# A change to a kernel

A Trainium2 kernel in Tile. Each change is traced through the code before it is run; then its result is given, and at the end why.

## The inputs

From the reference program:

~~~python
D_MODEL = 2048
BATCH = 1
SEQ = 256
DEPTH = 2
PLE_DIM = 256
N_EVEN = (DEPTH + 1) // 2
N_ODD = DEPTH // 2
CHUNK = 64
CONV_W = 4
EPS = 1e-6
A_DK = 128
A_WIDTH = D_MODEL // 2
A_HEADS = A_WIDTH // A_DK
A_DV = A_WIDTH // A_HEADS
A_QK = A_HEADS * A_DK
B_WIDTH = D_MODEL // 2
B_BLOCK = 128
B_BLOCKS = B_WIDTH // B_BLOCK
LRU_C = 8.0
C_DK = 128
C_DV = 256
C_WIDTH = D_MODEL
C_HEADS = C_WIDTH // C_DV
C_QK = C_HEADS * C_DK
EVEN_IN = 2 * A_QK + 2 * A_WIDTH + 2 * B_WIDTH
EVEN_MIX = A_WIDTH + B_WIDTH
ODD_IN = 2 * C_QK + 3 * C_WIDTH + 2 * C_HEADS
ODD_MIX = C_WIDTH
kernel_name = "hybrid_hgrn2_rglru_mlstm_trunk"
_drawn_inputs = setup_inputs
def setup_inputs(seed: int = 0) -> dict:
    key = jax.random.key(seed)
    ks = jax.random.split(key, 32)
    def nrm(k, shape, scale):
        return jax.random.normal(k, shape, jnp.float32) * scale
    u = jax.random.uniform(ks[12], (N_EVEN, B_WIDTH), jnp.float32, minval=0.9, maxval=0.999)
    a0 = u ** (1.0 / LRU_C)
    return {
        "x": nrm(ks[0], (BATCH, SEQ, D_MODEL), 1.0),
        "p": nrm(ks[1], (DEPTH, BATCH, SEQ, PLE_DIM), 1.0),
        "e_norm": 1.0 + nrm(ks[2], (N_EVEN, D_MODEL), 0.02),
        "e_w_in": nrm(ks[3], (N_EVEN, D_MODEL, EVEN_IN), D_MODEL ** -0.5),
        "a_lb_logits": nrm(ks[4], (N_EVEN + 1, A_QK), 0.1),
        "a_norm": 1.0 + nrm(ks[5], (N_EVEN, A_WIDTH), 0.02),
        "b_conv_w": nrm(ks[6], (N_EVEN, CONV_W, B_WIDTH), CONV_W ** -0.5),
        "b_conv_b": nrm(ks[7], (N_EVEN, B_WIDTH), 0.01),
        "b_w_r": nrm(ks[8], (N_EVEN, B_BLOCKS, B_BLOCK, B_BLOCK), B_BLOCK ** -0.5),
        "b_b_r": nrm(ks[9], (N_EVEN, B_WIDTH), 0.1),
        "b_w_i": nrm(ks[10], (N_EVEN, B_BLOCKS, B_BLOCK, B_BLOCK), B_BLOCK ** -0.5),
        "b_b_i": nrm(ks[11], (N_EVEN, B_WIDTH), 0.1),
        "b_lambda": jnp.log(a0) - jnp.log1p(-a0),
        "e_w_out": nrm(ks[13], (N_EVEN, EVEN_MIX, D_MODEL), EVEN_MIX ** -0.5),
        "o_norm": 1.0 + nrm(ks[14], (N_ODD, D_MODEL), 0.02),
        "o_w_in": nrm(ks[15], (N_ODD, D_MODEL, ODD_IN), D_MODEL ** -0.5),
        "c_conv_w": nrm(ks[16], (N_ODD, CONV_W, 2 * C_QK), CONV_W ** -0.5),
        "c_conv_b": nrm(ks[17], (N_ODD, 2 * C_QK), 0.01),
        "c_b_i": nrm(ks[18], (N_ODD, C_HEADS), 0.1),
        "c_b_f": jnp.linspace(3.0, 6.0, C_HEADS, dtype=jnp.float32)[None, :] + nrm(ks[19], (N_ODD, C_HEADS), 0.1),
        "c_norm": 1.0 + nrm(ks[20], (N_ODD, C_WIDTH), 0.02),
        "o_w_out": nrm(ks[21], (N_ODD, ODD_MIX, D_MODEL), ODD_MIX ** -0.5),
        "ple_w": nrm(ks[22], (DEPTH, PLE_DIM, D_MODEL), PLE_DIM ** -0.5),
        "ple_norm": 1.0 + nrm(ks[23], (DEPTH, D_MODEL), 0.02),
        "ple_gate_w": nrm(ks[24], (DEPTH, D_MODEL, D_MODEL), D_MODEL ** -0.5),
        "final_norm": 1.0 + nrm(ks[25], (D_MODEL,), 0.02),
    }
def setup_inputs(seed=0):
    import zlib
    import numpy as np
    out = dict(_drawn_inputs(seed))
    spreads = {}
    factors = {'e_norm': 4.76,
     'a_lb_logits': 8.0,
     'a_norm': 7.628,
     'b_conv_b': 4.057,
     'b_b_r': 8.0,
     'b_b_i': 8.0,
     'o_norm': 5.758,
     'c_conv_b': 200.0,
     'c_b_i': 64.0,
     'c_norm': 31.492,
     'ple_norm': 32.938,
     'final_norm': 20.155}
    for name, (base, spread) in spreads.items():
        noise = np.random.default_rng([zlib.crc32(name.encode()), seed]).standard_normal(out[name].shape)
        drawn = base * np.exp(spread * noise) if base else spread * noise
        out[name] = __import__('jax').numpy.asarray(drawn.astype(out[name].dtype))
    for name, factor in factors.items():
        out[name] = (out[name] * factor).astype(out[name].dtype)
    return out
~~~

## The kernel

This version passes the check below. Parts that the changes do not touch are left out, as marked.

~~~python
from contextlib import ExitStack
import numpy as np
import concourse.bacc as bacc
import concourse.bass as bass
import concourse.tile as tile
from concourse import mybir
from concourse.bass_utils import run_bass_kernel_spmd
from concourse._compat import with_exitstack
F32 = mybir.dt.float32
F32R = mybir.dt.float32r
I32 = mybir.dt.int32
U32 = mybir.dt.uint32
AF = mybir.ActivationFunctionType
ALU = mybir.AluOpType
PSUM = bass.MemoryType.PSUM
P = 128
T = 256
D = 2048
KT = D // P
EPS = 1e-6
RSQRT_MAGIC = 0x5F3759DF
ORDERS = {1: "3a5a6.2aA7b.4F.bb", 2: "3a5.2aA64.7F.bb"}
LATE = "c3a526.a7b4aAF.bb"
_PRM = [
    ("en", 16), ("on", 16),
# ... lines 26 to 37 left out
def trunk(ctx: ExitStack, tc: tile.TileContext, a, out):
    nc = tc.nc
    v, s, gp, te, sy = nc.vector, nc.scalar, nc.gpsimd, nc.tensor, nc.sync
    cp = ctx.enter_context(tc.tile_pool(name="cp", bufs=1))
    wp = ctx.enter_context(tc.tile_pool(name="wp", bufs=4))
    ap = ctx.enter_context(tc.tile_pool(name="ap", bufs=12))
    hp = ctx.enter_context(tc.tile_pool(name="hp", bufs=4))
    tp = ctx.enter_context(tc.tile_pool(name="tp", bufs=2))
    bp = ctx.enter_context(tc.tile_pool(name="bp", bufs=4))
    pm = ctx.enter_context(tc.tile_pool(name="pm", bufs=3, space=PSUM))
    px = ctx.enter_context(tc.tile_pool(name="px", bufs=3, space=PSUM))
    pst = ctx.enter_context(tc.tile_pool(name="pst", bufs=2, space=PSUM))
    dr = ctx.enter_context(tc.tile_pool(name="dr", bufs=1, space=bass.MemoryType.DRAM))
    lanes = {}
    last = {}
    def start(lane, gen):
        lanes.setdefault(lane, []).append(gen)
    def step(lane):
        q = lanes.get(lane)
        while q:
            if next(q[0], lanes) is not lanes:
                return True
            q.pop(0)
        return False
    def pump():
        with ExitStack() as behind:
            for ins in last.values():
                behind.enter_context(tc.issue_after(ins))
            for lane in list(lanes):
                step(lane)
    def drain(*which):
        for lane in which:
            while step(lane):
                pass
    prm = cp.tile([P, NPRM], F32, name="prm")
    cst = cp.tile([P, NCST], F32, name="cst")
    ones = cp.tile([P, T], F32, name="ones")
    v.memset(ones, 1.0)
    eps = cp.tile([P, 1], F32, name="eps")
# ... lines 77 to 79 left out
    for _ in range(8):
# ... lines 81 to 101 left out
    def load_weights(src, pieces=(1, 1), halves=(0, 1), rooms=None):
        parts = []
        for hf in halves:
            raw = wp.tile([P, 1024], F32, name="raw", tag="raw", bufs=5)
            hi, lo = rooms(hf) if rooms else (wp.tile([P, 1024], F32R, name=n, tag=n) for n in ("whi", "wlo"))
            n = 1024 // pieces[hf]
            for c in range(0, 1024, n):
                r, h, l = (x[:, c:c + n] for x in (raw, hi, lo))
                last["sp"] = sy.dma_start(out=r, in_=block(src, hf * 1024 + c, n)).ins
                with ExitStack() as order:
                    order.enter_context(tc.high_priority(offset=400))
                    last["act"] = s.copy(h, r).ins
                    last["dve"] = v.tensor_tensor(out=l, in0=r, in1=h.bitcast(F32), op=ALU.subtract).ins
            parts.append((hi, lo))
        return parts
    def act_pair():
        x = ap.tile([P, 1024], F32R, name="ahl", tag="ahl")
# ... lines 119 to 122 left out
        src = src.rearrange("p (k t) -> p k t", k=2)
# ... lines 124 to 126 left out
    def mm3(o, whi, wlo, x, k, first, end):
        te.matmul(o, whi, x[0][:, k], start=first, stop=False)
# ... lines 129 to 132 left out
    def project_tok(w, j, act, before=None, begun=None):
        ps = begun or [pm.tile([P, 512], F32, name="mm", tag="mm") for _ in range(2)]
        for kq in range(1 if begun else 0, 4):
            if before is not None:
                before(kq)
            quarter_tok(w, j, kq, act, ps)
        return ps
    def project_two(w, act, before):
        ps = [[pool.tile([P, 512], F32, name=name, tag=name) for _ in range(2)]
              for pool, name in ((pm, "mm"), (px, "mx"))]
        for j, kq in ((0, 0), (0, 1), (1, 0), (1, 1), (0, 2), (1, 2), (0, 3), (1, 3)):
            before(kq)
            quarter_tok(w, j, kq, act, ps[j])
            if kq == 3:
                yield ps[j]
    def chunks(w, n, act, before):
# ... lines 149 to 164 stand in the diff
        for b, hf, src in seven(w, 2, act, qs, (0,), *places(), home and home()):
            yield 2 + b, hf, src
    def quarter_tok(w, j, kq, act, ps):
        parts = load_weights(w[4 * j + kq])
        for hf in range(2):
            for kk in range(4):
                k = kq * 4 + kk
                hi, lo = parts[kk // 2]
                c = (kk % 2) * 512
                ah, al, _ = act[k // 2]
                xh, xl = (tokens(x, k % 2, hf) for x in (ah, al))
                wh, wl = hi[:, c:c + 512], lo[:, c:c + 512]
                te.matmul(ps[hf], xh, wh, start=(k == 0), stop=False, skip_group_check=True)
                te.matmul(ps[hf], xh, wl, start=False, stop=False, skip_group_check=True)
                last["pe"] = te.matmul(ps[hf], xl, wh, start=False, stop=(k == KT - 1), skip_group_check=True).ins
# ... lines 180 to 187 left out
    def product(o, stat, parts, first=False, end=False):
        n = 2 * len(parts)
        for k in range(n):
            xh, xl = (x[k] for x in stat)
            wh, wl = (x[:, (k % 2) * 512:(k % 2 + 1) * 512] for x in parts[k // 2])
            for i, (x, y) in enumerate(((xh, wh), (xh, wl), (xl, wh))):
                with ExitStack() as behind:
                    if k + i == 0:
                        behind.enter_context(tc.issue_after(last["pe"]))
                    last["pe"] = te.matmul(o, x, y, start=(first and k + i == 0), stop=(end and k == n - 1 and i == 2),
# ... lines 198 to 200 left out
    def plain(w, j, kq, act, ps, first=(False, False), end=False):
        parts = load_weights(w[4 * j + kq])
        for hf in range(2):
            product(ps[hf], stationary(act, (2 * kq, 2 * kq + 1), hf), parts, first[hf], end)
            if hf == 0:
                pump()
    def moved(qs, kq, pool, tag):
        for q, names in qs["tiles", kq]:
            t = pool.tile([P, 1024], F32R, name="q4", tag=tag)
            s.copy(t, q.bitcast(F32))
            known(qs, kq, t, names)
            yield
    def known(qs, kq, q, names):
        for n, name in enumerate(names):
            qs[name, kq] = [[q[:, i * 512 + n * T + k * P:i * 512 + n * T + (k + 1) * P] for k in range(2)]
                            for i in range(2)]
    def combos(act, kq, qs, pool, tag, bufs=None, offset=0):
        def whole(j):
            x = tp.tile([P, 512], F32, name="xr", tag="hn", bufs=3).rearrange("p (k t) -> p k t", k=2)
            v.tensor_tensor(out=x, in0=act[2 * kq + j][0], in1=act[2 * kq + j][1], op=ALU.add)
            return x[:, :, 0:P], x[:, :, P:T]
        def less(out, x, y):
            with tc.high_priority(offset=offset):
                v.tensor_tensor(out=out, in0=x, in1=y, op=ALU.subtract)
        def pair():
            c = tp.tile([P, 512], F32, name="qc", tag="th")
            return c, [c[:, i * T:(i + 1) * T].rearrange("p (k t) -> p k t", k=2) for i in range(2)]
        def keep(c, names):
            q = pool.tile([P, 1024], F32R, name="q4", tag=tag, bufs=bufs)
            with tc.high_priority(offset=offset):
                s.copy(q[:, 0:512], c)
                v.tensor_tensor(out=q[:, 512:1024], in0=c, in1=q[:, 0:512].bitcast(F32), op=ALU.subtract)
            known(qs, kq, q, names)
            qs.setdefault(("tiles", kq), []).append((q, names))
        while 2 * kq + 1 not in act:
            yield
        a11, a21 = whole(0)
        a12, a22 = whole(1)
        c, (c3, c1) = pair()
        less(c3, a21, a11)
        less(c1, a21, a22)
        keep(c, (3, 1))
        yield
        d, (c2, c4) = pair()
        less(c2, a11, c1)
        less(c4, a12, c2)
        keep(d, (2, 4))
        yield
    def seven(w, j, act, qs, kqs, room, part, home=None, order=None, acc=None, before=None, third=None):
        def src(b, side, kq):
            return block(w[4 * (j + b) + kq], side * 1024, 1024)
        def load(tile_of, b, side):
            tiles = []
            for kq in kqs:
                t = tile_of()
                last["sp"] = sy.dma_start(out=t, in_=src(b, side, kq)).ins
                tiles.append(t)
# ... lines 258 to 277 left out
        def combo(n):
            return [[t for kq in kqs for t in qs[n, kq][x]] for x in range(2)]
        if acc is None:
            acc = len(kqs) == 2
        rest = [kq for kq in range(4) if kq not in kqs]
        E = px.tile([P, 512], F32, name="mx", tag="mx")
        A, F, B = (pm.tile([P, 512], F32, name="mm", tag="mm") for _ in range(3))
# ... lines 285 to 288 left out
        if acc:
            add_loaded(X)
        with tc.high_priority(offset=450):
            if home is not None:
                with tc.issue_after(last["act"]):
                    s.copy(E, home)
# ... lines 295 to 352 left out
        for _ in range(3):
# ... lines 354 to 384 left out
        s.activation(sq, src, AF.Square, accum_out=o)
    def scaled_split(src, g, k, hi, lo):
        s.activation(hi, src, AF.Copy, scale=pc(g, k))
        v.scalar_tensor_tensor(lo, src, pc(g, k), hi.bitcast(F32), op0=ALU.mult, op1=ALU.subtract)
# ... lines 389 to 393 left out
    def pair_of(hq, j):
        return hq[j // 2][:, (j % 2) * 512:(j % 2 + 1) * 512]
# ... lines 396 to 418 left out
    def embed(w, pact, tile_of, first=None):
        pls = []
        for b in range(2):
            head = first and b == 0
            if head:
                part, pact = load_head(w[0])
                parts = [part] + load_weights(w[0], (1, 2), (1,))
            else:
                parts = load_weights(w[b], *(((2, 1),) if first else ()))
            if first and b:
                first()
            for c, (hi, lo) in enumerate(parts):
# ... lines 431 to 436 left out
                pool, name = (px, "mx") if c == 0 and (first or b == 0) else (pm, "mm")
                ps = [pool.tile([P, 512], F32, name=name, tag=name) for _ in range(2)]
                halves = []
                for n, (hf, k, x, y, o, w_) in enumerate(terms):
                    mine = [m for m, t in enumerate(terms) if t[0] == hf]
                    with ExitStack() as behind:
                        if first and "pe" in last:
                            behind.enter_context(tc.issue_after(last["pe"]))
# ... lines 445 to 450 left out
                    with ExitStack() as order:
                        order.enter_context(tc.high_priority(offset=600 if first else 450))
                        if hf and (b or not first):
# ... lines 454 to 456 left out
                        if not first:
                            last["out", hf] = ins
                    halves.append(pl)
                pls.append(halves)
        return pls
    def ple_norm(pls, pss, rp):
        for g in range(4):
            for hf, pl in enumerate(pls[g]):
                squared(pl, pss[:, g, hf:hf + 1])
            yield
        v.tensor_scalar(rp, rsqrt_cols(total(pss, 4)), 0.5, None, op0=ALU.mult)
        yield
    def half_row(pool, tag, bufs, i, b, on=gp):
        t = pool.tile([P, 1024], F32, name="row", tag=tag, bufs=bufs)
        on.dma_start(out=t, in_=a["rows"][i, b * 1024:(b + 1) * 1024].partition_broadcast(P))
# ... lines 472 to 474 left out
    def ple_gain(pls, load):
# ... lines 476 to 478 left out
        for g in range(4):
            for pl in pls[g]:
                v.tensor_tensor(out=pl, in0=pl, in1=rows[g // 2][:, (g % 2) * 512:(g % 2 + 1) * 512], op=ALU.mult)
            yield
    def to_features(h, c, act, gain, name, more=None):
        w = room("w")
        w5 = w.rearrange("p (j c h t) -> p h c j t", j=4, c=4, h=2)
        for hf in range(2):
            v.transpose(w5[:, hf], h[:, hf].rearrange("p (c j q) -> p c j q", c=4, j=4))
        r = room("r")
        yield from across(w, r, f"d{name}{c}", 7 if c == 2 else 6)
        r5 = r.rearrange("p (i c h t) -> p c h i t", i=4, c=4, h=2)
        for b in range(2):
            if gain:
                x = tp.tile([P, 512], F32, name="xr", tag="hn", bufs=3)
                for k in range(2):
                    s.activation(x[:, k * T:(k + 1) * T].rearrange("p (h i t) -> p h i t", h=2, i=4), r5[:, 2 * b + k],
                                 AF.Copy, scale=pc(gain, 4 * c + 2 * b + k))
# ... lines 497 to 505 left out
        if more is not None:
            yield
            more(c, r5)
    def ready(act, lane):
        def before(kq):
            while 2 * kq + 1 not in act:
                step(f"{lane}{kq}")
        return before
    def out_proj(hq, parts, lane, act=None):
        act = {} if act is None else act
        for c, hf, src in parts:
            drain("home")
            if src is not None:
                with tc.high_priority(offset=100):
                    v.tensor_tensor(out=hq[c][:, hf], in0=src, in1=hq[c][:, hf], op=ALU.add)
            if hf:
# ... lines 522 to 529 stand in the diff
            h = hq[c][:, hf]
            s.activation(th, src, AF.Tanh, scale=0.5)
            v.scalar_tensor_tensor(th, th, 1.0, pls[c][hf], op0=ALU.add, op1=ALU.mult)
            v.scalar_tensor_tensor(h, th, rp[:, hf:hf + 1], h, op0=ALU.mult, op1=ALU.add)
            if not hf:
                continue
            start(f"{lane}{c}", to_features(hq[c], c, nxt, gain, lane, more))
# ... lines 537 to 543 stand in the diff
    l0 = ctx.enter_context(ExitStack())
    p0 = l0.enter_context(tc.tile_pool(name="p0", bufs=8, side="right"))
    m0_scope = ExitStack()
    m0 = m0_scope.enter_context(tc.tile_pool(name="m0", bufs=2))
    pls = embed(a["pw"], None, lambda: p0.tile([P, 512], F32, name="pl", tag="pl"),
                lambda: sy.dma_start(out=prm, in_=a["prm"]))
    identr = cp.tile([P, 8], F32R, name="identr")
    gsr = cp.tile([P, 40], F32R, name="gsr")
    acth = []
    xt = [hp.tile([P, 1024], F32, name="xt", tag="h") for _ in range(4)]
    xss = cp.tile([P, 2, 2], F32, name="xss")
    def load_xt(i):
        sy.dma_start(out=xt[i], in_=a["x"][i // 2 * P:(i // 2 + 1) * P, i % 2 * 1024:(i % 2 + 1) * 1024])
    def x_norm():
# ... lines 558 to 564 left out
        norm["rt"] = rsqrt_cols(y)
        half_norm()
        yield
    def load_x(i):
        t = m0.tile([P, 1024], F32, name="xq", tag="fq"[i % 2])
        sy.dma_start(out=t, in_=block(a["xT"], i * 1024, 1024))
        xq.append(t)
        for j in (2 * i, 2 * i + 1):
            acth.append(gained(pair_of(xq, j), "en", j))
        if i >= 2:
            load_xt(i - 2)
        if i == 2:
            start("norm", x_norm())
    norm = {}
    pss0, hss0 = (cp.tile([P, 4, 2], F32, name=n) for n in ("pss0", "hss0"))
    rp0 = small(2, "rp0")
    def half_norm():
        norm["rth"] = tp.tile([P, 2], F32, name="rth", tag="rth")
        v.tensor_scalar(norm["rth"], norm["rt"], 0.5, None, op0=ALU.mult)
    def room(which):
        return bp.tile([P, 1024], F32, name=which, tag="wt")
    def across(w, r, name, lag):
# ... lines 587 to 592 left out
        for _ in range(lag):
            yield
    def landed(u, name, lag):
        w = room("w")
        w5 = w.rearrange("p (j c h t) -> p h c j t", j=4, c=4, h=2)
        for hf in range(2):
            v.transpose(w5[:, hf], u[hf].rearrange("p (c j q) -> p c j q", c=4, j=4))
        r = room("r")
        yield from across(w, r, name, lag)
        return r
    def in_order(x, c, n):
        return x[:, c * T:(c + n) * T].rearrange("p (ch i t) -> p ch i t", ch=2 * n, i=4)
    def as_read(r, c, n):
        return r.rearrange("p (i ch t) -> p ch i t", i=4, ch=8)[:, 2 * c:2 * (c + n)]
    def feature_major(u, gain, first, y, lag):
        r = yield from landed((u[:, 0], u[:, 1]), f"du{gain}{first}", lag)
        r5 = r.rearrange("p (i c h t) -> p c h i t", i=4, c=4, h=2)
        for b in range(2):
            x = tp.tile([P, 512], F32, name="xr", tag="hn", bufs=3)
            for k in range(2):
                s.activation(x[:, k * T:(k + 1) * T].rearrange("p (h i t) -> p h i t", h=2, i=4), r5[:, 2 * b + k],
                             AF.Copy, scale=pc(gain, first + 2 * b + k))
            y[first // 2 + b] = split_act(x, "y")
    def gate_tok(w, j, act, u):
        ps = project_tok(w, j, act)
        with tc.high_priority(offset=100):
            for hf in range(2):
                s.activation(u[:, hf], ps[hf], AF.Tanh, scale=norm["rth"][:, hf:hf + 1])
                v.scalar_tensor_tensor(u[:, hf], u[:, hf], 1.0, ps[hf], op0=ALU.add, op1=ALU.mult)
    mx, e0, e1, lb, omb, sp, ez, z2, pol, sp8, spm8 = (small(8, n) for n in (
        "mx", "e0", "e1", "lb", "omb", "sp", "ez", "z2", "pol", "sp8", "spm8"))
    def derive():
# ... lines 625 to 628 left out
        v.tensor_tensor(out=mx, in0=pall("lg0"), in1=pall("lg1"), op=ALU.max)
        v.tensor_tensor(out=e0, in0=pall("lg0"), in1=mx, op=ALU.subtract)
        v.tensor_tensor(out=e1, in0=pall("lg1"), in1=mx, op=ALU.subtract)
        s.activation(e0, e0, AF.Exp)
        s.activation(e1, e1, AF.Exp)
        v.tensor_tensor(out=e1, in0=e0, in1=e1, op=ALU.add)
        v.reciprocal(e1, e1)
        v.tensor_tensor(out=lb, in0=e0, in1=e1, op=ALU.mult)
        v.tensor_scalar(omb, lb, -1.0, 1.0, op0=ALU.mult, op1=ALU.add)
        yield
    def decay():
        lam = pall("lam")
        s.activation(ez, lam, AF.Abs)
        s.activation(ez, ez, AF.Exp, scale=-1.0)
# ... lines 643 to 660 left out
    if True:
        ew = a["ew"]
        fs, qs, ks, xcs = {}, {}, {}, {}
        def scaled_tok(j, before=None):
            ps = project_tok(ew, j, acth, before)
            if before is not None:
                for i in (2, 3):
                    load_xt(i)
            while "rt" not in norm:
                step("norm")
            u = [tp.tile([P, 512], F32, name="us", tag="hn", bufs=3) for _ in range(2)]
# ... lines 672 to 699 left out
        def attention(g):
# ... lines 701 to 705 left out
            fe, fo = (f.rearrange("p (n j two) -> p n j two", j=16, two=2)[:, :, :, i] for i in range(2))
            def tiles():
                while waiting:
                    waiting.pop()()
                ps = px.tile([P, 512], F32, name="mx", tag="mx")
# ... lines 711 to 731 left out
            for B in (2, 8):
                n = 256 // B
                q4, k4 = (x.rearrange("p (n b) -> p n b", b=4 * B) for x in (q, k))
# ... lines 735 to 769 left out
                ps = px.tile([P, 512], F32, name="mx", tag="mx")[:, 0:256].rearrange("p (c t) -> p c t", t=32)
# ... lines 771 to 796 left out
            ps = px.tile([P, 512], F32, name="mx", tag="mx")
# ... lines 798 to 805 left out
            waiting.append(lambda: read_out(g, A, Ac, vts[g]))
            if g:
                waiting.pop()()
        def i_proj(g):
            ps = project_tok(a["ei"], g, acth)
            vt = hp.tile([P, 1024], F32, name="vt", tag="h")
            for hf in range(2):
                s.activation(vt[:, hf * 512:(hf + 1) * 512], ps[hf], AF.Copy, scale=norm["rt"][:, hf:hf + 1])
            vts.append(vt)
        def read_out(g, A, Ac, vt):
            o = hp.tile([P, 2, 512], F32, name="o", tag="h")
            ss, t, r, yh = (m0.tile([P, 8], F32, name=n) for n in ("hss", "hnt", "hnr", "hny"))
            pss = []
            for hf in range(2):
                ps = px.tile([P, 512], F32, name="mx", tag="mx")
                for c in range(4):
                    oc = ps[:, c * P:(c + 1) * P]
                    te.matmul(oc, Ac[:, c, :] if hf else A[:, 2 * c, :], vt[:, c * P:(c + 1) * P],
                              start=True, stop=(hf == 0))
                    if hf:
                        te.matmul(oc, A[:, 2 * c + 1, :], vt[:, 512 + c * P:512 + (c + 1) * P], start=False, stop=True)
                pss.append(ps)
# ... lines 828 to 833 left out
            for hf in range(2):
                rc = r[:, hf * 4:(hf + 1) * 4]
                v.tensor_scalar(rc, rc, norm["rth"][:, hf:hf + 1], None, op0=ALU.mult)
# ... lines 837 to 840 left out
        def xb_use(g, u):
            r = yield from landed(u, f"dxb{g}", 6)
            xc = m0.tile([P, 1536], F32, name="xc", tag="q")[:, 0:1024]
# ... lines 844 to 851 left out
        def rg_lru(r):
            while r not in xcs:
# ... lines 854 to 857 left out
            av = m0.tile([P, 1024], F32, name="av", tag="f")
            tt = m0.tile([P, 1024], F32, name="tt", tag="k")
            it = m0.tile([P, 1024], F32, name="it", tag="it", bufs=1)
            bh, bl = (hp.tile([P, 2, 512], F32R, name=n, tag="h") for n in ("bh", "bl"))
# ... lines 862 to 865 left out
            for j in range(2):
                for w, (dst, bias) in enumerate(((av, "bbr"), (it, "bbi"))):
                    pool, tag = ((pst, "st"), (px, "mx"))[j]
# ... lines 869 to 879 left out
            for c in range(4):
                b = 4 * r + c
                cc = slice(c * T, (c + 1) * T)
                with tc.issue_after(gate):
                    s.activation(tt[:, cc], av[:, cc], AF.Tanh, scale=sp8[:, b:b + 1])
                    s.activation(av[:, cc], av[:, cc], AF.Exp, scale=spm8[:, b:b + 1])
# ... lines 886 to 894 left out
            s.activation(tt, tt, AF.Sqrt, scale=0.25)
# ... lines 896 to 900 left out
        def gated_mix(j, u):
            r = yield from landed((u[:, 0], u[:, 1]), f"dzb{j}", 6)
            while ("h", j) not in res:
# ... lines 904 to 909 left out
        def conv(dst, ps, wname, nb, bname, b):
            s.activation(dst, ps, AF.Identity, scale=pc(wname, 3 * nb + b), bias=pc(bname, b))
# ... lines 912 to 919 left out
        def combine():
            for g in [g for g in held if ("o", g) in res]:
# ... lines 922 to 924 left out
                start(f"fm{g}", feature_major(u, "an", 4 * g, y, 6))
        for g in range(2):
            start(f"f{g}", f_use(g, scaled_tok(2 * g, None if g else load_x)))
            step(f"f{g}")
            if g == 0:
                start("par", decay())
            start(f"q{g}", q_use(g, scaled_tok(2 * g + 1)))
            step(f"q{g}")
            if g == 0:
                drain("norm", "par")
                start("pl", ple_norm(pls, pss0, rp0))
            start("att", attention(g))
        for g in range(2):
            i_proj(g)
            start(f"xb{g}", xb_use(g, scaled_tok(4 + g)))
            step(f"xb{g}")
            start("rg", rg_lru(g))
        for g in range(2):
# ... lines 943 to 950 stand in the diff
            with tc.high_priority(offset=450):
                for hf in range(2):
                    th = tp.tile([P, 512], F32, name="th", tag="th")
                    s.activation(th, ps[hf], AF.Tanh, scale=norm["rth"][:, hf:hf + 1])
                    s.activation(u[:, hf], ps[hf], AF.Copy, scale=norm["rt"][:, hf:hf + 1])
                    v.scalar_tensor_tensor(u[:, hf], th, 1.0, u[:, hf], op0=ALU.add, op1=ALU.mult)
            if g == 0:
                drain("att")
                combine()
            start(f"fm{2 + g}", gated_mix(g, u))
            step(f"fm{2 + g}")
        drain("rg", "pl")
    hq = []
    def load_hq(i, behind):
        t = hp.tile([P, 2, 512], F32, name="hq", tag="h")
        with tc.issue_after(behind):
            gp.dma_start(out=t, in_=a["x"].rearrange("(h p) f -> p h f", h=2)[:, :, i * 512:(i + 1) * 512])
        hq.append(t)
# ... lines 969 to 984 stand in the diff
        return (lambda: pe0[0].tile([P, 1024], F32, name="ch", tag="ch", bufs=2),
                pieces(pe0[0].tile([P, 1024], F32, name="pr", tag="pr")))
    pe0 = []
    act = out_proj(hq, mixed(), "fe")
    e0 = pe0[0]
# ... lines 990 to 996 stand in the diff
    gps = pst.tile([P, 512], F32, name="st", tag="st")
    held5 = []
    def gate_sums(c, r5):
        held5.append((c, r5))
        if c % 2 == 0:
            return
        for n, r in held5:
            for x in range(4):
# ... lines 1005 to 1011 stand in the diff
            yield
        for c in range(4):
            d = dr.tile([P, 2, 512], F32, name=f"dh{c}")
            sy.dma_start(out=d, in_=hq[c])
            away.append(d)
            yield
            yield
    start("spill", spill(hq))
    l0.close()
    v.tensor_copy(gsr, gsum)
    v.memset(identr.bitcast(F32), 0.0)
    for c in (0, 32):
        v.tensor_copy(identr[c:c + 8], ident[0:8, 0:8])
    norm.clear()
    def hidden_norm():
        yield
        norm["rt"] = rsqrt_cols(total(hss0, 4))
        yield
        yield
        norm["rs"] = free_copy(norm["rt"], "hrs")
        half_norm()
        yield
    start("norm", hidden_norm())
    with tc.tile_pool(name="m1", bufs=2) as m1:
        qk = {}
        def features(t, j):
            w = room("w")
            w5 = w.rearrange("p (j c h t) -> p h c j t", j=4, c=4, h=2)
            for hf in range(2):
                v.transpose(w5[:, hf], t[:, hf].rearrange("p (c j q) -> p c j q", c=4, j=4))
            r = room("r")
            yield from across(w, r, f"dqk{j}", 6)
            r5 = r.rearrange("p (i c h t) -> p c h i t", i=4, c=4, h=2)
            for b in range(2):
                x = tp.tile([P, 512], F32, name="xr", tag="hn", bufs=3)
                if b == 0:
                    both = m1.tile([P, 1024], F32, name="qk", tag="qk", bufs=4)
                d = both[:, b * 512:(b + 1) * 512]
                for i in range(2):
                    n = 4 * j + 2 * b + i
                    dst = d[:, i * T:(i + 1) * T]
                    pi = x[:, i * T:(i + 1) * T]
                    s.copy(pi.rearrange("p (h i t) -> p h i t", h=2, i=4), r5[:, 2 * b + i])
                    s.activation(dst, pi, AF.Identity, scale=pc("ccw", 48 + n), bias=pc("ccb", n))
                    for k in range(2, -1, -1):
                        sh = 3 - k
                        v.scalar_tensor_tensor(dst[:, sh:T], pi[:, 0:T - sh], pc("ccw", k * 16 + n), dst[:, sh:T],
                                               op0=ALU.mult, op1=ALU.add)
                th = tp.tile([P, 512], F32, name="th", tag="th")
                s.activation(th, d, AF.Tanh, scale=0.5)
# ... lines 1062 to 1087 stand in the diff
        pM = []
        def gate_stats():
            v.memset(ae, 0.0)
            gm = tp.tile([P, 512], F32R, name="gm", tag="th").rearrange("p (s t) -> p s t", s=2)
            s.copy(gm[:, 0], gps[:, 0:T])
            v.tensor_tensor(out=gm[:, 1], in0=gps[:, 0:T], in1=gm[:, 0].bitcast(F32), op=ALU.subtract)
            yield
            ps = px.tile([P, 512], F32, name="mx", tag="mx")
            for i in range(2):
                te.matmul(ps[0:40, 0:T], gsr, gm[:, i], start=(i == 0), stop=(i == 1))
            cbi = prm[0:8, PRM["cbi"][0]:PRM["cbi"][0] + 1]
            cbf = prm[0:8, PRM["cbf"][0]:PRM["cbf"][0] + 1]
            for x, c, b in ((li, 0, cbi), (xf, 32, cbf)):
                v.tensor_tensor(out=x, in0=ps[c:c + 8, 0:T], in1=norm["rs"][c:c + 8], op=ALU.mult)
                v.tensor_scalar(x, x, b, None, op0=ALU.add)
            s.activation(ab, xf, AF.Abs)
            s.activation(ab, ab, AF.Exp, scale=-1.0)
            v.tensor_scalar(ab, ab, 1.0, None, op0=ALU.add)
            s.activation(ab, ab, AF.Ln)
            v.scalar_tensor_tensor(lf, xf, 0.0, ab, op0=ALU.min, op1=ALU.subtract)
            v.tensor_tensor_scan(Bc, ones[0:8, :], lf, 0.0, op0=ALU.mult, op1=ALU.add)
            v.tensor_tensor(out=av, in0=li, in1=Bc, op=ALU.subtract)
            v.tensor_tensor_scan(Mx, ones[0:8, :], av, 0.0, op0=ALU.mult, op1=ALU.max)
            v.tensor_tensor(out=enm, in0=Bc, in1=Mx, op=ALU.add)
            s.activation(enm, enm, AF.Exp, scale=-1.0)
            pM.append(split_rows(Mx))
# ... lines 1114 to 1122 left out
        den, ss, fac = (m1.tile([P, 16], F32, name=n, bufs=1) for n in ("den", "ss", "fac"))
        def room2(which):
            return bp.tile([P, 1024], F32R, name=which, tag="wt")
        def mix(j):
            ps = px.tile([P, 512], F32, name="mx", tag="mx")
# ... lines 1128 to 1130 left out
            wt = room("wt")[:, 0:768].rearrange("p (i t) -> p i t", i=2)
            v.tensor_tensor(out=wt[:, :, 0:T], in0=tri2.unsqueeze(1).to_broadcast([P, 2, T]), in1=p3, op=ALU.subtract)
            v.tensor_tensor(out=wt[:, :, T:384], in0=tri2[:, 0:P].unsqueeze(1).to_broadcast([P, 2, P]),
                            in1=p3[:, :, P:T], op=ALU.subtract)
            for i in range(2):
                hd = 2 * j + i
                s.activation(wt[:, i, 0:T], wt[:, i, 0:T], AF.Exp, bias=aT[:, 0, 0, hd:hd + 1])
                s.activation(wt[:, i, T:384], wt[:, i, T:384], AF.Exp, bias=aT[:, 0, 1, hd:hd + 1])
            yield
            while 4 + j not in qk:
# ... lines 1141 to 1145 left out
            with tc.high_priority(offset=450):
                for hl, src in ((qhl, qk[j].rearrange("p (i t) -> p i t", i=2)),
                                (khl, qk[4 + j].rearrange("p (i t) -> p i t", i=2)[:, :, 0:P])):
# ... lines 1149 to 1151 left out
            for i in range(2):
                q, k = qk[j][:, i * T:(i + 1) * T], qk[4 + j][:, i * T:(i + 1) * T]
                sc = px.tile([P, 512], F32, name="mx", tag="mx")
                for n, (x, z) in enumerate(((0, 0), (0, 1), (1, 0))):
                    te.matmul(sc[:, 0:T], khl[:, x, i], qhl[:, z, i], start=(n == 0), stop=(n == 2))
                te.matmul(sc[:, T:384], k[:, P:T], q[:, P:T], start=True, stop=True)
                v.scalar_tensor_tensor(wt[:, i, :], sc[:, 0:384], SC, wt[:, i, :], op0=ALU.mult, op1=ALU.mult)
            sh, sl = (bp.tile([P, 1024], F32R, name=n, tag="wt")[:, 0:768].rearrange("p (i t) -> p i t", i=2)
                      for n in ("sh", "sl"))
            s.copy(sh, wt)
            v.tensor_tensor(out=sl, in0=wt, in1=sh.bitcast(F32), op=ALU.subtract)
            yield
            while len(vts) <= j:
                yield
            vh, vl = vts[j]
            nm = m1.tile([P, 2, 512], F32, name="num", tag="vt", bufs=6)
            for i in range(2):
                pool, tag = ((px, "mx"), (pst, "st"))[i]
                for hf in range(2):
                    c = hf * 8 + 2 * j + i
                    ps = pool.tile([P, 512], F32, name="nu", tag=tag)[:, 0:VW]
                    for b, o in ((0, hf * P), (1, T))[:1 + hf]:
                        for x, y, n in ((sh, vh, VW), (sl, vh, VW), (sh, vl, T)):
                            te.matmul(ps[:, 0:n], x[:, i, o:o + P], y[:, b, i], start=(b == 0 and x is sh and y is vh),
                                      stop=(b == hf and y is vl))
# ... lines 1177 to 1182 left out
        def mix_norm():
            t, r, yh = (m1.tile([P, 16], F32, name=n, bufs=1) for n in ("nwt", "nwr", "nwy"))
            s.activation(den, den, AF.Abs)
            v.tensor_tensor(out=den.rearrange("p (h n) -> p h n", h=2), in0=den.rearrange("p (h n) -> p h n", h=2),
                            in1=aT[:, 1, :, 0:8], op=ALU.max)
            v.tensor_scalar(den, den, 1e21, EPS ** 0.5, op0=ALU.min, op1=ALU.mult)
            v.tensor_tensor(out=den, in0=den, in1=den, op=ALU.mult)
            v.scalar_tensor_tensor(den, ss, 1.0 / 256, den, op0=ALU.mult, op1=ALU.add)
            newton(den, t, r, yh)
            for hf in range(2):
                c = slice(hf * 8, hf * 8 + 8)
                v.tensor_scalar(fac[:, c], r[:, c], 0.5, None, op0=ALU.mult)
            yield
        store_of = []
        turn = []
        def value_halves():
# ... lines 1199 to 1205 stand in the diff
        def values():
            for j, hf, src in value_halves():
                if hf == 0:
                    vt = m1.tile([P, 2, 2, VW], F32R, name="vt", tag="vt", bufs=6)
                    gp.memset(vt.bitcast(F32)[:, :, :, 256:VW], 1.0)
                    vl = ap.tile([P, 1024], F32R, name="vl", tag="ahl").rearrange("p (h i e) -> p h i e", h=2, i=2)
                with tc.high_priority(offset=450):
                    src = src.rearrange("p (i e) -> p i e", i=2)
                    s.activation(vt[:, hf, :, 0:256], src, AF.Copy, scale=norm["rt"][:, hf:hf + 1])
                    v.scalar_tensor_tensor(vl[:, hf], src, norm["rt"][:, hf:hf + 1], vt[:, hf, :, 0:256].bitcast(F32),
                                           op0=ALU.mult, op1=ALU.subtract)
                if hf == 0:
                    continue
                vts.append((vt, vl))
                if j == 0:
                    drain("qk0", "qk2")
# ... lines 1222 to 1226 left out
        def part():
            n = len(turn) % 4
            turn.append(n)
            return store_of[n // 2][:, n % 2 * 512:(n % 2 + 1) * 512]
        def chain():
            return m1.tile([P, 1024], F32, name="ch", tag="ch", bufs=2)
        def chain2():
            return m1.tile([P, 1024], F32, name="ch", tag="qk", bufs=4)
        def pair(w, jj, two):
            return seven(w, jj, acth, qs, (0, 1) if two else (0,), chain2 if two else chain, part)
# ... lines 1237 to 1241 left out
        for jj in (0, 2):
            ths = [m1.tile([P, 2, 512], F32, name="tho", tag="vt", bufs=6) for _ in range(2)]
            for b, hf, src in pair(a["oog"], jj, jj):
                s.activation(ths[b][:, hf], src, AF.Tanh, scale=norm["rth"][:, hf:hf + 1])
                if hf:
                    held.append((jj + b, ths[b]))
                    if jj + b == 0:
                        drain("mix")
                        start("combos", combos(acth, 1, qs, ap, "ahl"))
                    mixed_gates()
            drain("combos")
        pact = load_p()
        for jj in (0, 2):
            us = [m1.tile([P, 2, 512], F32, name="u", tag="vt", bufs=6) for _ in range(2)]
            for b, hf, src in pair(a["oz"], jj, True):
                j, u = jj + b, us[b]
                with tc.high_priority(offset=100):
                    s.activation(u[:, hf], src, AF.Silu, scale=norm["rt"][:, hf:hf + 1])
# ... lines 1260 to 1264 left out
                if hf:
                    start(f"fm{j}", feature_major(u, "cn", 4 * j, y, 5))
        hq = []
        def home():
            for _ in range(4):
                yield
            for c in range(4):
                t = hp.tile([P, 2, 512], F32, name="hq", tag="h")
                sy.dma_start(out=t, in_=away[c])
                hq.append(t)
                yield
        start("home", home())
        pairs = []
        def pl_half():
            n = len(pairs)
            pairs.append(pairs[n - 2] if n % 4 > 1 else m1.tile([P, 1024], F32, name="pl", tag="qk", bufs=4))
            return pairs[n][:, n % 4 // 2 * 512:(n % 4 // 2 + 1) * 512]
        pls = embed(a["pw1"], pact, pl_half)
        pss = m1.tile([P, 4, 2], F32, name="pss", bufs=1)
        rp = m1.tile([P, 2], F32, name="rp", bufs=1)
        fnr = []
        def embed_norm():
            yield
            yield from ple_gain_squares()
            v.tensor_scalar(rp, rsqrt_cols(total(pss, 4)), 0.5, None, op0=ALU.mult)
        def ple_gain_squares():
            rows = []
            for g in range(8):
                if g < 2:
                    rows.append(half_row(m1, "vt", 6, 1, g, sy))
                for hf in range(2):
                    if g < 4:
                        squared(pls[g][hf], pss[:, g, hf:hf + 1])
                    else:
                        pl = pls[g - 4][hf]
# ... lines 1300 to 1302 left out
        step("fm3")
        start("emb", embed_norm())
        def in_m1():
            return chain, pieces(m1.tile([P, 1024], F32, name="pr", tag="vt", bufs=6))
        act, qs1 = {}, {}
        out_proj(hq, two_and_seven(a["oo"], y, ready(y, "fm"), (m1, "vt", 6), in_m1, lambda: hq[3][:, 0],
                                   lambda: start("combos", combos(act, 0, qs1, m1, "vt", 6, 450))), "fo", act)
        drain("emb", "combos")
        hss = m1.tile([P, 5, 2], F32, name="hss", bufs=1)
        def gated(n, ps, tr, pl, hf, on_act=True):
            th = tp.tile([P, 512], F32, name="th", tag="th")[:, 0:pl.shape[1]]
            s.activation(th, ps, AF.Tanh, scale=0.5)
            v.scalar_tensor_tensor(th, th, 1.0, pl, op0=ALU.add, op1=ALU.mult)
            v.scalar_tensor_tensor(pl, th, rp[:, hf:hf + 1], tr, op0=ALU.mult, op1=ALU.add)
            o = hss[:, n, hf:hf + 1]
# ... lines 1318 to 1320 left out
            else:
                s.activation(warm, th[:, 0:1], AF.Abs_reciprocal_sqrt, scale=0.0, bias=1.0)
                sq = tp.tile([P, 512], F32, name="sq", tag="sq", bufs=1)[:, 0:pl.shape[1]]
                v.scalar_tensor_tensor(sq, pl, 1.0, pl, op0=ALU.mult, op1=ALU.mult, accum_out=o)
        def final_rows():
            for _ in range(5):
                yield
            fnr.extend(row(m1, "vt", 6, 2))
        start("fnr", final_rows())
        warm = tp.tile([P, 1], F32, name="warm", tag="warm", bufs=1)
        def gates():
            third = [pst.tile([P, 512], F32, name="st", tag="st") for _ in range(2)]
            before = ready(act, "fo")
            yield from seven(a["g1"], 0, act, qs1, (0,), *in_m1(), order=LATE, before=before, third=third)
            for hf, ps in enumerate(project_tok(a["g1"], 2, act, None, third)):
                yield 2, hf, ps
        for g, hf, src in gates():
            drain("fnr")
# ... lines 1339 to 1341 left out
        def last_chunk():
            parts = {}
# ... lines 1344 to 1354 left out
            def spare(hf):
                return (bp.tile([P, 1024], F32R, name="whe", tag="wt"),
                        m1.tile([P, 1024], F32R, name="wle", tag="vt", bufs=6))
# ... lines 1358 to 1366 left out
        def store(hf, g, c, n, o, on=sy):
# ... lines 1368 to 1391 left out
        s.activation(r, x, AF.Abs_reciprocal_sqrt, scale=1.0 / D, bias=p0)
# ... lines 1393 to 1440 left out
def layout(x, p, e_norm, e_w_in, a_lb_logits, a_norm, b_conv_w, b_conv_b, b_w_r, b_b_r, b_w_i, b_b_i, b_lambda,
# ... lines 1442 to 1464 left out
    order = [f[:, :512], q[:, :512], f[:, 512:], q[:, 512:], xb, zb]
# ... lines 1466 to 1502 left out
~~~

## The check

Each version is built for the chip and then run in the instruction-level simulator with its race detector on. The run must end, and the outputs must be finite and agree with the reference within bounds. A version can fail by a data race, a semaphore race, a deadlock, NaN or inf, wrong values, a read of memory that it has not written, or a refusal by the build. The simulator fills memory that was never written with NaN and refuses most reads of bytes that still belong to an earlier tile. Tile gives a tile its slot at its first write; tiles of one tag take their slots in the order in which the code first writes them, while other ready work may be reordered; a deadlock over slots is found when the kernel is built.

## Change 1, to the kernel above

~~~diff
--- before.py
+++ after.py
@@ -149,16 +149,12 @@
         yield from project_two(w, act, before)
         for j in range(2, n):
             yield project_tok(w, j, act)
-    def two_and_seven(w, act, before, where, places, home=None, begin=None, first=None, qs=None):
-        if first is not None:
-            drain("combos")
-            yield from seven(w, 0, act, qs, (0,), *first(), order="3a5a6.27ba4AF.bb", acc=True, before=before)
-        else:
-            qs = {}
-            start("combos", combos(act, 0, qs, *where))
-            for c, ps in enumerate(project_two(w, act, before)):
-                for hf in range(2):
-                    yield c, hf, ps[hf]
+    def two_and_seven(w, act, before, where, places, home=None, begin=None):
+        qs = {}
+        start("combos", combos(act, 0, qs, *where))
+        for c, ps in enumerate(project_two(w, act, before)):
+            for hf in range(2):
+                yield c, hf, ps[hf]
         drain("combos")
         if begin is not None:
             begin()
@@ -522,8 +518,7 @@
                 start(f"{lane}{c}", to_features(hq[c], c, act, None, lane))
                 step(f"{lane}{c}")
         return act
-    def ple_gate(hq, parts, pls, rp, hss, gain, lane, more):
-        nxt = {}
+    def ple_gate(hq, parts, pls, rp, hss, gain, lane, more, nxt):
         for c, hf, src in parts:
             drain("pg")
             th = tp.tile([P, 512], F32, name="th", tag="th")
@@ -537,7 +532,6 @@
             step(f"{lane}{c}")
             for hf in range(2):
                 squared(hq[c][:, hf], hss[:, c, hf:hf + 1])
-        return nxt
     def small(n, name, rows=P):
         return cp.tile([rows, n], F32, name=name)
     xq = []
@@ -943,8 +937,6 @@
             held[g] = hp.tile([P, 2, 512], F32, name="u", tag="h")
             gate_tok(a["ez"], g, acth, held[g])
             combine()
-        qsy = {}
-        start("combos", combos(y, 0, qsy, ap, "ahl"))
         for g in range(2):
             ps = project_tok(ew, 6 + g, acth)
             u = hp.tile([P, 2, 512], F32, name="u", tag="h")
@@ -969,16 +961,14 @@
     for i in range(2):
         load_hq(i, last["hop"])
     def mixed():
-        for c, hf, src in two_and_seven(a["eo"], y, ready(y, "fm"), None, in_e0, None, in_m0_end, in_m0, qsy):
+        for c, hf, src in two_and_seven(a["eo"], y, ready(y, "fm"), (ap, "ahl"), in_e0):
             if hf == 0 and c in (1, 2):
                 load_hq(c + 1, last["hop"])
+            if (c, hf) == (0, 0):
+                m0_scope.close()
+                wg = ctx.enter_context(tc.tile_pool(name="wgp", bufs=1))
+                pe0.extend((l0.enter_context(tc.tile_pool(name="e0", bufs=1)), wg))
             yield c, hf, src
-    def in_m0():
-        return (lambda: m0.tile([P, 1024], F32, name="ch", tag="f"),
-                pieces(m0.tile([P, 1536], F32, name="pr", tag="q")[:, 0:1024]))
-    def in_m0_end():
-        m0_scope.close()
-        pe0.append(l0.enter_context(tc.tile_pool(name="e0", bufs=1)))
     def pieces(tile):
         return iter([tile[:, 0:512], tile[:, 512:1024]]).__next__
     def in_e0():
@@ -990,7 +980,7 @@
     start("pg", ple_gain(pls, lambda: row(e0, "row", 2, 0)))
     gr = e0.tile([P, KT, 16], F32, name="gr")
     sy.dma_start(out=gr, in_=a["ogf"])
-    wt = e0.tile([P, KT, 32], F32, name="wg")
+    wt = pe0[1].tile([P, KT, 32], F32, name="wg")
     gp.memset(wt, 0.0)
     with tc.issue_after(last["dve"]):
         v.tensor_tensor(out=wt[:, :, 0:16], in0=gr, in1=pall("on").unsqueeze(2).to_broadcast([P, KT, 16]), op=ALU.mult)
@@ -1005,7 +995,14 @@
                 te.matmul(gps[32 * x:32 * x + 32, 0:T].rearrange("p (h i t) -> p h i t", h=2, i=4), wt[:, 4 * n + x],
                           r[:, x], start=(n == 0), stop=(n == 3))
         held5.clear()
-    acth = ple_gate(hq, two_and_seven(a["g0"], act, ready(act, "fe"), (e0, "q4", 2), in_e0), pls, rp0, hss0, "on", "fg", gate_sums)
+    acth, qs = {}, {}
+    def early():
+        yield from combos(acth, 0, qs, ap, "ahl")
+        for _ in range(8):
+            yield
+        yield from moved(qs, 0, hp, "h")
+    ple_gate(hq, two_and_seven(a["g0"], act, ready(act, "fe"), (e0, "q4", 2), in_e0, None, lambda: start("early", early())),
+             pls, rp0, hss0, "on", "fg", gate_sums, acth)
     away = []
     def spill(hq):
         for _ in range(5):
@@ -1062,26 +1059,33 @@
                 v.scalar_tensor_tensor(d, th, 1.0, d, op0=ALU.add, op1=ALU.mult)
                 qk[2 * j + b] = d
                 yield
-        qs = {}
-        def early():
-            for _ in range(10):
-                yield
-            yield from combos(acth, 0, qs, hp, "h")
-        start("combos", early())
-        for j, ps in enumerate(chunks(a["oqk"], 4, acth, ready(acth, "fg"))):
-            if j == 0:
+        def in_ap():
+            return ap.tile([P, 1024], F32, name="ch", tag="ahl")
+        def queries_keys():
+            third = [px.tile([P, 512], F32, name="mx", tag="mx") for _ in range(2)]
+            pr = pieces(m1.tile([P, 1024], F32, name="pr", tag="vt", bufs=6))
+            while (4, 0) not in qs:
+                step("early")
+            yield from seven(a["oqk"], 0, acth, qs, (0,), in_ap, pr, order="c3a526.a7b4aAF.bb", acc=True,
+                             before=ready(acth, "fg"), third=third)
+            for j, begun in ((2, third), (3, None)):
+                for hf, ps in enumerate(project_tok(a["oqk"], j, acth, None, begun)):
+                    yield j, hf, ps
+        for j, hf, src in queries_keys():
+            if (j, hf) == (0, 0):
                 drain("norm")
-            t = m1.tile([P, 2, 512], F32, name="tqk", tag="vt", bufs=6)
-            for hf in range(2):
-                s.activation(t[:, hf], ps[hf], AF.Copy, scale=norm["rt"][:, hf:hf + 1])
-            start(f"qk{j}", features(t, j))
-            step(f"qk{j}")
+            if hf == 0:
+                t = m1.tile([P, 2, 512], F32, name="tqk", tag="vt", bufs=6)
+            s.activation(t[:, hf], src, AF.Copy, scale=norm["rt"][:, hf:hf + 1])
+            if hf:
+                start(f"qk{j}", features(t, j))
+                step(f"qk{j}")
         VW = 258
         vts = []
         def t8(name):
             return m1.tile([8, T], F32, name=name, bufs=1)
-        li, xf, ab, Bc, Mx = (t8(n) for n in ("li", "xf", "ab", "Bc", "Mx"))
-        lf = xf
+        li, xf, ab, Bc = (t8(n) for n in ("li", "xf", "ab", "Bc"))
+        lf, Mx = xf, ab
         ae = m1.tile([64, T], F32, name="ae", bufs=1)
         av, enm = ae[0:8], ae[32:40]
         aT = m1.tile([P, 2, 2, 32], F32, name="aT", bufs=1)
@@ -1199,7 +1203,7 @@
             for j in range(2):
                 for hf, ps in enumerate(project_tok(a["ov"], j, acth)):
                     yield j, hf, ps
-            drain("combos", "spill")
+            drain("early", "spill")
             store_of.extend(hp.tile([P, 1024], F32, name="pr", tag="h") for _ in range(2))
             for b, hf, src in seven(a["ov"], 2, acth, qs, (0,), chain, part, acc=True):
                 yield 2 + b, hf, src
~~~

### Trace

1. Hunks in order.
 - `two_and_seven` loses `first`/`qs`; it always starts `combos` and runs `project_two` (PSUM `pm`/"mm" and `px`/"mx", two tiles each).
 - `ple_gate` fills a caller's dict `nxt`.
 - The early `combos(y, 0, qsy, ap, "ahl")` goes; `mixed()` passes `(ap, "ahl")`, closes `m0` at (0, 0), and opens `wgp` and `e0`.
 - `wt` moves from `e0` to `wgp` ([P, 16, 32] F32, 2048 bytes per partition).
 - `early` runs `combos(acth)` into "ahl", then `moved` into `hp`/"h".
 - `queries_keys` replaces `chunks` with `seven`, with `third` from `px` and chain tiles from "ahl".
 - `Mx` aliases `ab`; `drain("early", "spill")` renames a lane.

2. Callers. Are the argument lists consistent? `mixed` gives five arguments; `home` and `begin` default to None, and `home and home()` is then None. The `g0` call gives None and a lambda for `begin`. The "fo" call gives home and begin in the same positions as before. `ple_gate` gets `acth` as `nxt`, and its body still names `nxt`. No `in_m0` or `qsy` user remains in the printed lines. Closed by the signature.

3. Closing `m0` earlier. Does anything allocate from `m0` after (0, 0)? `project_two` yields `ps[0]` only at (0, 3), after `before(0)` to `before(3)`; `while 2 * kq + 1 not in act: step(...)` has by then traced y[1], y[3], y[5], y[7]. "att", "rg" and "pl" were drained earlier. `av`, `tt` and the `read_out` tiles belong to those stages, and `rg` waits for `xc`. `in_e0` reads `pe0[0]` only when `places()` runs, after `project_two`, so `pe0` is filled. On the left side the order is wgp, then e0; `l0.close()` removes e0 and leaves wgp, which belongs to ctx. Closed.

4. `wt` in `wgp`. `gp.memset(wt, 0.0)` and the DVE multiply write it before `gate_sums` reads it; `pe0[1]` exists after `out_proj`. Space: with e0 open the sum is unchanged, 2048 bytes moved. With m1 open it grows 2048 and loses the `Mx` tile, 256 × 4 = 1024 bytes, so net +1024. The total cannot be formed because tiles are left out; the growth is small.

5. "ahl", 12 slots, first layer. y takes 8, its combos 2, fe chunk 0 takes 2: 12. Chunk 1's pair waits. Can that lock? It needs a y tile to be released; the last readers are `seven` products of y, which need weights, y and the two q tiles, none of them produced by fe chunk 1. This `seven` takes no printed "hn" tile. Closed on the printed lines.

6. "ahl" during the gate. The fe act holds 8, acth chunk 0 takes 2, acth chunk 1 takes 2, the q tiles of `early` take 2: 14 against 12, so one pair waits. If q waits, `c` and `d` of `combos` hold both "th" slots, and `ple_gate`'s next `th` waits. Does `seven` need that evacuation to finish reading act? Its E, A, F, B are allocated once at its head, after chunks 0 and 1 were given their `th` tiles (emitted before `begin()`). The remaining products of act write those four tiles. Whether any product rewrites a yielded bank stands in left-out lines. On the printed ones, act is released without the later `th`, and the two waiting tiles then get slots. `gate_sums` needs only `r5` and `wt`. No cycle shown.

7. "ahl" in `queries_keys`. acth 8, q 2, `ch` 2: exactly 12. `chain` elsewhere has bufs=2 for the same role, so two at a time suffice. Could later `ch` tiles take slots ahead of acth[6], acth[7]? They would be released by products emitted before the quarter that needs kq 3, since `before(kq)` steps fg3 only there. F32 and F32R tiles of [P, 1024] have the same bytes. Closed.

8. Combos availability. `while (4, 0) not in qs: step("early")` runs until `known` for (2, 4); name 4 arrives with the second `keep`. acth[1] is present, since chunk 0's lane started before chunk 3. If fg0 were unfinished, `combos` would only yield for ever while nothing stepped fg0. The seven of `g0` pumps all lanes for several quarters, against a lag of 6, and fg0 was started before chunk 1's last quarter. `drain` of "early" is not called earlier. This is the narrowest build loop; the exact pump count is partly left out, but the margin appears wide.

9. `moved`. Two "h" tiles are first written by `s.copy(t, q.bitcast(F32))`; hp has 4 slots, held by hq[0..3]. A slot needs `spill`'s `sy.dma_start(out=d, in_=hq[c])`. Can spill wait on moved? It reads only hq. Pump puts it behind `last["sp"]`, a weight load. A cycle would need that load to wait on a product that reads the moved copy. `early` takes 2 combos yields and 8 more after acth[1], and `spill` emits its first DMAs at its sixth and eighth step. If the products take their operands before `known` rebinds them, they read the "ahl" q and no edge exists. After that, `raw` has 5 slots and rooms 2, so loads run a bit ahead. A cycle is possible only if moved rebinds well before spill starts; the counts lean against it.

10. Data of `moved`: hi and lo are both already F32R values, so the copy keeps them, and `known` indexes the same layout (512 for lo, n·256, k·128). Later `value_halves` drains "early" before `seven` reads them; the two moved tiles plus two `store_of` tiles make 4 "h" slots, with hq spilled by the same drain. Closed.

11. PSUM. `third` takes 2 of 3 "mx", `E` the third; A, F, B take the 3 "mm". `gps` holds one of two "st", which this seven does not take. `gate_stats` allocates its "mx" later. `project_tok(..., begun)` starts at kq 1; kq 0 is the "c" of the order, the same string as `LATE`, so `start` is issued once per bank. No second accumulation group opens in a bank. After `third` is evacuated, chunk 3 uses "mm". Closed.

12. Outputs. `seven` yields (b, hf, src); `t` is made at hf 0 and consumed at hf 1, the protocol `ple_gate` and `values` also rely on. The first `s.activation` is preceded by `drain("norm")`, so `norm["rt"]` exists. "vt" has 6 slots: pr plus four t at most is 5.

13. `Mx` = `ab`. Last read of `ab` is `lf = min(xf, 0) − ab`; the scan writes `Mx` two instructions later, reading `ones` and `av`, which lie elsewhere. `enm` and `split_rows(Mx)` then read the new bytes. The Trainium skill says a same-engine read-after-write still needs a semaphore; the dependence runs through one tile, so it is tracked and waited on. Closed.

14. Weighing. No certain fault was found. Riskiest access: the moved copies in "h" behind the spill. A slot deadlock there or in step 6 remains the main alternative, with space second. The forecast is a pass.

Verdict before the run: it passes the check (chance of passing: 73 in 100).

### Result

The version passed the check. It also gave the right result on a Trainium2 chip.

## Why change 1 passed

A near version was refused by the build:

~~~text
ValueError: Not enough space for pool "m0" with 39.9375 kb per partition, max_allocated=0 in MemoryType.SB. There was 38.5 kb per partition left
  Pool allocated at kernel.py:541
  line 1502, in kernel: trunk(tc, args, out)
~~~

From that version to this one:

~~~diff
--- before.py
+++ after.py
@@ -967,5 +967,6 @@
             if (c, hf) == (0, 0):
                 m0_scope.close()
-                pe0.append(l0.enter_context(tc.tile_pool(name="e0", bufs=1)))
+                wg = ctx.enter_context(tc.tile_pool(name="wgp", bufs=1))
+                pe0.extend((l0.enter_context(tc.tile_pool(name="e0", bufs=1)), wg))
             yield c, hf, src
     def pieces(tile):
@@ -980,5 +981,5 @@
     gr = e0.tile([P, KT, 16], F32, name="gr")
     sy.dma_start(out=gr, in_=a["ogf"])
-    wt = cp.tile([P, KT, 32], F32, name="wg")
+    wt = pe0[1].tile([P, KT, 32], F32, name="wg")
     gp.memset(wt, 0.0)
     with tc.issue_after(last["dve"]):
~~~

One tight place is SBUF space while `m0` is open, and there the pool that holds `wt` decides. It is `[P, KT, 32]` F32: 16 × 32 × 4 = 2048 bytes per partition.

Here `wt = pe0[1].tile(...)` lives in `wgp`, opened only after `m0_scope.close()`, so its bytes are never held together with `m0`. Relative to the starting kernel, where `wt` sat in `e0`, `m0` has no new neighbour. `wgp` belongs to `ctx`, so it survives `l0.close()`.

The near version had `wt = cp.tile(...)`. `cp` is open from the start, and the message says `m0` needs 39.9375 kb with 38.5 kb left: 1.4375 kb short. Taking 2 kb out of `cp` leaves 40.5 kb, which fits with 0.5625 kb over. The message does not name `wt`; the two printed hunks and this arithmetic pin it.

The deciding rule, that a pool must fit beside all pools open with it, comes from the message. That the pool opened first pays for a tile first written much later is likely, read from message and diff together. The simulator and the chip each ran this version correctly.

The trace in hindsight. Step 4 came nearest: it sized `wt` and followed e0 and m1, but never asked about `m0`, the pool the near run shows to be tight; step 3 gave the order, `m0` closed before the pools open. Step 13 is false: the scan does not write `Mx` "two instructions later" but three after the `lf` instruction, behind the `Bc` scan and the `av` subtraction; its conclusion stands. Steps 6 and 8 left slots and pump counts to left-out lines, step 9 only weighed its counts, and step 11 guessed the meaning of "c". The pass settles their build deadlock doubts and the m1 total; the chip's right result covers the values.

To carry over. When a change moves a tile between pools, add its bytes per partition against every pool open during the new pool's whole life, not only against those open where the tile is used. A late tile put in a kernel-long pool can crowd out an earlier scoped one.
